# Expert-row gather issued one block further ahead, and a looser ScalarE wait in the attention softmax with four row-sum columns

A Trainium2 kernel in raw Bass, reviewed for correctness before it was run.

## The reference

~~~python
import math
import jax, jax.numpy as jnp
from jax import lax
import numpy as np
D_MODEL = 1024
BATCH = 1
SEQ = 1024
DEPTH = 1
GRID_W = 64
CTX_LEN = 256
MLA_HEADS = 8
QK_NOPE = 64
QK_ROPE = 32
V_DIM = 64
Q_LORA = 256
KV_LORA = 128
ROPE_AXIS = QK_ROPE // 2
ROPE_BASE = 10000.0
Q_BLOCK = 128
ATTN_SCALE = (QK_NOPE + QK_ROPE) ** -0.5
POOL_WINDOWS = (2, 4, 8, 16)
POOL_GROUP = 64
POOL_WIDTH = POOL_GROUP * len(POOL_WINDOWS)
CONV_WIDTH = 256
CONV_K = 31
MLA_WIDTH = MLA_HEADS * V_DIM
MIX_WIDTH = MLA_WIDTH + POOL_WIDTH + CONV_WIDTH
OFF_KV = Q_LORA
OFF_KR = OFF_KV + KV_LORA
OFF_POOL = OFF_KR + QK_ROPE
OFF_CONV = OFF_POOL + POOL_WIDTH
IN_COLS = OFF_CONV + 2 * CONV_WIDTH
N_EXPERTS = 32
TOP_K = 4
N_GROUPS = 4
TOPK_GROUPS = 2
D_EXPERT = 256
D_SHARED = 256
ROUTED_SCALE = 2.5
ALPHA = (2 * DEPTH) ** 0.25
BETA = (8 * DEPTH) ** -0.25
EPS = 1e-6
kernel_name = 'hybrid_mla_pool_conv_moe_dit'
def _layernorm(x, g=None, b=None):
    x32 = x.astype(jnp.float32)
    mu = jnp.mean(x32, axis=-1, keepdims=True)
    var = jnp.mean(jnp.square(x32 - mu), axis=-1, keepdims=True)
    y = (x32 - mu) * lax.rsqrt(var + EPS)
    if g is not None:
        y = y * g + b
    return y.astype(x.dtype)
def _rmsnorm(x, g):
    x32 = x.astype(jnp.float32)
    y = x32 * lax.rsqrt(jnp.mean(jnp.square(x32), axis=-1, keepdims=True) + EPS)
    return (y * g).astype(x.dtype)
def _modulate(z, shift, scale):
    return _layernorm(z) * (1.0 + scale) + shift
def _post_norm(z, y, gate, g, b):
    return _layernorm(ALPHA * z + gate * y, g, b)
def _axial_tables(row, col):
    inv = ROPE_BASE ** (-jnp.arange(0, ROPE_AXIS, 2, dtype=jnp.float32) / ROPE_AXIS)
    ang_r = row.astype(jnp.float32)[:, None] * inv
    ang_c = col.astype(jnp.float32)[:, None] * inv
    return (jnp.cos(ang_r), jnp.sin(ang_r), jnp.cos(ang_c), jnp.sin(ang_c))
def _rotate(x, cos, sin):
    x1, x2 = jnp.split(x, 2, axis=-1)
    return jnp.concatenate([x1 * cos - x2 * sin, x2 * cos + x1 * sin], axis=-1)
def _rope_2d(x, tabs):
    cr, sr, cc, sc = (t.astype(x.dtype) for t in tabs)
    return jnp.concatenate([_rotate(x[..., :ROPE_AXIS], cr, sr),
                            _rotate(x[..., ROPE_AXIS:], cc, sc)], axis=-1)
def _mla_q(q_c, q_norm_g, w_uq):
    b, n, _ = q_c.shape
    q = (_rmsnorm(q_c, q_norm_g) @ w_uq).reshape(b, n, MLA_HEADS, QK_NOPE + QK_ROPE)
    return q[..., :QK_NOPE], q[..., QK_NOPE:]
def _mla_kv(kv_c, k_rope, kv_norm_g, w_ukv):
    b, n, _ = kv_c.shape
    kv = (_rmsnorm(kv_c, kv_norm_g) @ w_ukv).reshape(b, n, MLA_HEADS, QK_NOPE + V_DIM)
    return kv[..., :QK_NOPE], kv[..., QK_NOPE:], k_rope
def _latent_attention(qn, qr_rot, qr_raw, kn_all, v_all, kr_ctx, kr_lat):
    b, n, h, _ = qn.shape
    nb = n // Q_BLOCK
    def blocks(t):
        return jnp.swapaxes(t.reshape(b, nb, Q_BLOCK, h, t.shape[-1]), 0, 1)
    def one_block(args):
        qn_b, qrr_b, qr0_b = args
        s_nope = jnp.einsum('bqhd,bkhd->bhqk', qn_b, kn_all)
        s_rope = jnp.concatenate([
            jnp.einsum('bqhr,bkr->bhqk', qr0_b, kr_ctx),
            jnp.einsum('bqhr,bkr->bhqk', qrr_b, kr_lat)],
            axis=-1)
        p = jax.nn.softmax((s_nope + s_rope).astype(jnp.float32) * ATTN_SCALE, axis=-1)
        return jnp.einsum('bhqk,bkhd->bqhd', p.astype(v_all.dtype), v_all)
    o = lax.map(one_block, (blocks(qn), blocks(qr_rot), blocks(qr_raw)))
    return jnp.swapaxes(o, 0, 1).reshape(b, n, h * V_DIM)
def _context_attention(qn, qr, kn, kr, v):
    b, n = qn.shape[:2]
    s = jnp.einsum('bqhd,bkhd->bhqk', qn, kn) + jnp.einsum('bqhr,bkr->bhqk', qr, kr)
    p = jax.nn.softmax(s.astype(jnp.float32) * ATTN_SCALE, axis=-1)
    return jnp.einsum('bhqk,bkhd->bqhd', p.astype(v.dtype), v).reshape(b, n, MLA_WIDTH)
def _multiscale_pool(u, pool_w, pool_scale):
    b, n, ch = u.shape
    u32 = u.astype(jnp.float32)
    cs = jnp.concatenate([jnp.zeros((b, 1, ch), jnp.float32), jnp.cumsum(u32, axis=1)], axis=1)
    t = jnp.arange(n)
    outs = []
    for gi, w in enumerate(POOL_WINDOWS):
        lo = w // 2
        hi = w - 1 - lo
        start = jnp.clip(t - lo, 0, n)
        end = jnp.clip(t + hi + 1, 0, n)
        seg = cs[..., gi * POOL_GROUP:(gi + 1) * POOL_GROUP]
        mean = (jnp.take(seg, end, axis=1) - jnp.take(seg, start, axis=1)) / \
            (end - start).astype(jnp.float32)[None, :, None]
        diff = (mean - u32[..., gi * POOL_GROUP:(gi + 1) * POOL_GROUP]).astype(u.dtype)
        outs.append(diff @ pool_w[gi])
    return jnp.concatenate(outs, axis=-1) * pool_scale
def _conformer_conv(u2, conv_dw, conv_b, conv_ln_g, conv_ln_b, conv_pw):
    a, g = jnp.split(u2, 2, axis=-1)
    u = a * jax.nn.sigmoid(g)
    y = lax.conv_general_dilated(
        u, conv_dw[:, None, :], window_strides=(1,),
        padding=[(CONV_K // 2, CONV_K // 2)],
        dimension_numbers=('NWC', 'WIO', 'NWC'),
        feature_group_count=CONV_WIDTH) + conv_b
    y = jax.nn.silu(_layernorm(y, conv_ln_g, conv_ln_b))
    return y @ conv_pw
def _mix_out(att, p, pool_w, pool_scale, conv_dw, conv_b, conv_ln_g, conv_ln_b, conv_pw, w_out):
    pool = _multiscale_pool(p[..., OFF_POOL:OFF_CONV], pool_w, pool_scale)
    conv = _conformer_conv(p[..., OFF_CONV:], conv_dw, conv_b, conv_ln_g, conv_ln_b, conv_pw)
    return jnp.concatenate([att, pool, conv], axis=-1) @ w_out
def _swiglu(t, wg, wu, wd):
    return (jax.nn.silu(t @ wg) * (t @ wu)) @ wd
def _moe(h, router_w, router_bias, exp_wg, exp_wu, exp_wd, sh_wg, sh_wu, sh_wd):
    shape = h.shape
    t = h.reshape(-1, shape[-1])
    scores = jax.nn.sigmoid((t @ router_w).astype(jnp.float32))
    sel = scores + router_bias
    grp = sel.reshape(-1, N_GROUPS, N_EXPERTS // N_GROUPS)
    gscore = jnp.sum(lax.top_k(grp, 2)[0], axis=-1)
    _, gidx = lax.top_k(gscore, TOPK_GROUPS)
    gmask = jnp.sum(jax.nn.one_hot(gidx, N_GROUPS), axis=1) > 0
    emask = jnp.repeat(gmask, N_EXPERTS // N_GROUPS, axis=-1)
    _, eidx = lax.top_k(jnp.where(emask, sel, -jnp.inf), TOP_K)
    w = jnp.take_along_axis(scores, eidx, axis=-1)
    w = w / jnp.sum(w, axis=-1, keepdims=True) * ROUTED_SCALE
    gates = jnp.einsum('tk,tke->te', w, jax.nn.one_hot(eidx, N_EXPERTS)).astype(t.dtype)
    def add_expert(acc, xs):
        g_e, wg_e, wu_e, wd_e = xs
        return acc + g_e[:, None] * _swiglu(t, wg_e, wu_e, wd_e), None
    out, _ = lax.scan(add_expert, _swiglu(t, sh_wg, sh_wu, sh_wd),
                      (gates.T, exp_wg, exp_wu, exp_wd))
    return out.reshape(shape)
def setup_inputs(seed: int = 0) -> dict:
    key = jax.random.key(seed)
    ks = iter(jax.random.split(key, 40))
    L = DEPTH
    def nrm(shape, scale=1.0):
        return jax.random.normal(next(ks), shape, jnp.float32) * scale
    def gain(shape):
        return 1.0 + nrm(shape, 0.02)
    return {
        'x': nrm((BATCH, SEQ, D_MODEL)),
        'c': nrm((BATCH, D_MODEL)),
        'ctx': nrm((BATCH, CTX_LEN, D_MODEL)),
        'c_ctx': nrm((D_MODEL,)),
        'ada_w': nrm((L, D_MODEL, 6 * D_MODEL), 0.5 * D_MODEL ** -0.5),
        'ada_b': nrm((L, 6 * D_MODEL), 0.02),
        'w_in': nrm((L, D_MODEL, IN_COLS), D_MODEL ** -0.5),
        'q_norm_g': gain((L, Q_LORA)),
        'w_uq': nrm((L, Q_LORA, MLA_HEADS * (QK_NOPE + QK_ROPE)), Q_LORA ** -0.5),
        'kv_norm_g': gain((L, KV_LORA)),
        'w_ukv': nrm((L, KV_LORA, MLA_HEADS * (QK_NOPE + V_DIM)), KV_LORA ** -0.5),
        'pool_w': nrm((L, len(POOL_WINDOWS), POOL_GROUP, POOL_GROUP), POOL_GROUP ** -0.5),
        'pool_scale': gain((L, POOL_WIDTH)),
        'conv_dw': nrm((L, CONV_K, CONV_WIDTH), CONV_K ** -0.5),
        'conv_b': nrm((L, CONV_WIDTH), 0.02),
        'conv_ln_g': gain((L, CONV_WIDTH)),
        'conv_ln_b': nrm((L, CONV_WIDTH), 0.02),
        'conv_pw': nrm((L, CONV_WIDTH, CONV_WIDTH), CONV_WIDTH ** -0.5),
        'w_out': nrm((L, MIX_WIDTH, D_MODEL), BETA * MIX_WIDTH ** -0.5),
        'ln1_g': gain((L, D_MODEL)),
        'ln1_b': nrm((L, D_MODEL), 0.02),
        'router_w': nrm((L, D_MODEL, N_EXPERTS), D_MODEL ** -0.5),
        'router_bias': nrm((L, N_EXPERTS), 0.01),
        'exp_wg': nrm((L, N_EXPERTS, D_MODEL, D_EXPERT), D_MODEL ** -0.5),
        'exp_wu': nrm((L, N_EXPERTS, D_MODEL, D_EXPERT), D_MODEL ** -0.5),
        'exp_wd': nrm((L, N_EXPERTS, D_EXPERT, D_MODEL), BETA * D_EXPERT ** -0.5),
        'sh_wg': nrm((L, D_MODEL, D_SHARED), D_MODEL ** -0.5),
        'sh_wu': nrm((L, D_MODEL, D_SHARED), D_MODEL ** -0.5),
        'sh_wd': nrm((L, D_SHARED, D_MODEL), BETA * D_SHARED ** -0.5),
        'ln2_g': gain((L, D_MODEL)),
        'ln2_b': nrm((L, D_MODEL), 0.02),
    }
def reference(x, c, ctx, c_ctx, ada_w, ada_b, w_in, q_norm_g, w_uq, kv_norm_g, w_ukv,
              pool_w, pool_scale, conv_dw, conv_b, conv_ln_g, conv_ln_b, conv_pw, w_out,
              ln1_g, ln1_b, router_w, router_bias, exp_wg, exp_wu, exp_wd,
              sh_wg, sh_wu, sh_wd, ln2_g, ln2_b):
    n_lat = x.shape[1]
    n_rows = n_lat // GRID_W
    row = jnp.broadcast_to(jnp.arange(n_rows)[:, None], (n_rows, GRID_W)).reshape(-1)
    col = jnp.broadcast_to(jnp.arange(GRID_W)[None, :], (n_rows, GRID_W)).reshape(-1)
    tabs_k = _axial_tables(row, col)
    tabs_q = tuple(tb[:, None, :] for tb in tabs_k)
    zl, zc = x, ctx
    for l in range(DEPTH):
        last = l == DEPTH - 1
        mod_l = jnp.split((jax.nn.silu(c) @ ada_w[l] + ada_b[l])[:, None, :], 6, axis=-1)
        mod_c = jnp.split(jax.nn.silu(c_ctx) @ ada_w[l] + ada_b[l], 6, axis=-1)
        mix_p = (pool_w[l], pool_scale[l], conv_dw[l], conv_b[l], conv_ln_g[l],
                 conv_ln_b[l], conv_pw[l], w_out[l])
        moe_p = (router_w[l], router_bias[l], exp_wg[l], exp_wu[l], exp_wd[l],
                 sh_wg[l], sh_wu[l], sh_wd[l])
        pl = _modulate(zl, mod_l[0], mod_l[1]) @ w_in[l]
        hc = _modulate(zc, mod_c[0], mod_c[1])
        if last:
            pc_kv = hc @ w_in[l][:, OFF_KV:OFF_POOL]
        else:
            pc = hc @ w_in[l]
            pc_kv = pc[..., OFF_KV:OFF_POOL]
        kn_c, v_c, kr_c = _mla_kv(pc_kv[..., :KV_LORA], pc_kv[..., KV_LORA:],
                                  kv_norm_g[l], w_ukv[l])
        kn_l, v_l, kr_l = _mla_kv(pl[..., OFF_KV:OFF_KR], pl[..., OFF_KR:OFF_POOL],
                                  kv_norm_g[l], w_ukv[l])
        qn_l, qr_l = _mla_q(pl[..., :OFF_KV], q_norm_g[l], w_uq[l])
        att_l = _latent_attention(qn_l, _rope_2d(qr_l, tabs_q), qr_l,
                                  jnp.concatenate([kn_c, kn_l], axis=1),
                                  jnp.concatenate([v_c, v_l], axis=1),
                                  kr_c, _rope_2d(kr_l, tabs_k))
        zl = _post_norm(zl, _mix_out(att_l, pl, *mix_p), mod_l[2], ln1_g[l], ln1_b[l])
        zl = _post_norm(zl, _moe(_modulate(zl, mod_l[3], mod_l[4]), *moe_p),
                        mod_l[5], ln2_g[l], ln2_b[l])
        if not last:
            qn_c, qr_c = _mla_q(pc[..., :OFF_KV], q_norm_g[l], w_uq[l])
            att_c = _context_attention(qn_c, qr_c, kn_c, kr_c, v_c)
            zc = _post_norm(zc, _mix_out(att_c, pc, *mix_p), mod_c[2], ln1_g[l], ln1_b[l])
            zc = _post_norm(zc, _moe(_modulate(zc, mod_c[3], mod_c[4]), *moe_p),
                            mod_c[5], ln2_g[l], ln2_b[l])
    return zl
_drawn_inputs = setup_inputs
def setup_inputs(seed=0):
    import zlib
    import numpy as np
    out = dict(_drawn_inputs(seed))
    spreads = {}
    factors = {'ctx': 5.581,
     'c_ctx': 4.342,
     'q_norm_g': 8.0,
     'w_uq': 3.166,
     'kv_norm_g': 8.0,
     'pool_scale': 29.609,
     'conv_b': 7.883,
     'conv_ln_g': 110.221,
     'conv_ln_b': 87.567,
     'ln2_g': 25.817,
     'ln2_b': 23.949}
    for name, (base, spread) in spreads.items():
        noise = np.random.default_rng([zlib.crc32(name.encode()), seed]).standard_normal(out[name].shape)
        drawn = base * np.exp(spread * noise) if base else spread * noise
        out[name] = __import__('jax').numpy.asarray(drawn.astype(out[name].dtype))
    for name, factor in factors.items():
        out[name] = (out[name] * factor).astype(out[name].dtype)
    return out
~~~

## The kernel before

This version passed the check below.

Parts that the change does not touch are left out, as marked.

~~~python
from contextlib import ExitStack
import numpy as np
import concourse.bass as bass
from concourse import mybir
F32 = mybir.dt.float32
I32 = mybir.dt.int32
ALU = mybir.AluOpType
ACT = mybir.ActivationFunctionType
AX = mybir.AxisListType
P = 128
D = 1024
KD = D // P
LT, CT = 8, 2
NT = LT + CT
SEQ, CTX = LT * P, CT * P
KEYS = SEQ + CTX
GRID_W = 64
HEADS, NOPE, ROPE, VD = 8, 64, 32, 64
HD = NOPE + ROPE
QL, KVL = 256, 128
QKV = QL + KVL + ROPE
POOL_W = (2, 4, 8, 16)
PG = 64
CW = 256
TAPS = 31
CPAD = TAPS // 2
PPAD = max(POOL_W) // 2
IN_COLS = QKV + CW + 2 * CW
SCALE = float(HD) ** -0.5
ALPHA = 2.0 ** 0.25
EPS = 1e-6
E = 32
GROUPS, GE = 4, 8
TOPK = 4
FE = 256
ROUTED_SCALE = 2.5
BLOCKS = SEQ * TOPK // P + E
BIG = 1e30
R_C, R_CC, R_MOD1, R_MOD2 = 0, 8, 16, 32
R_PSC, R_CB, R_LG, R_LB, R_QG, R_KVG, R_DW = 48, 50, 52, 54, 56, 58, 59
N_ROWS = R_DW + 2 * TAPS
C_ID, C_TRI, C_WINV, C_EDGE, C_IOTA = 0, 128, 256, 258, 290
C_TOK, C_GT, C_GE, C_COS, C_SIN = 322, 330, 346, 362, 490
N_CONST = 618
def shape_constants():
    t = np.zeros((P, N_CONST), np.float32)
    t[:, C_ID:C_ID + P] = np.eye(P)
    t[:, C_TRI:C_TRI + P] = np.triu(np.ones((P, P)), 1)
    for j in range(2):
        for s in range(2):
            w = POOL_W[2 * j + s]
            rows = slice(PG * s, PG * (s + 1))
            t[rows, C_WINV + j] = 1.0 / w
            pos = np.concatenate([np.arange(PPAD), np.arange(SEQ - PPAD, SEQ)])
            lo, hi = w // 2, w - 1 - w // 2
            n = np.clip(pos + hi + 1, 0, SEQ) - np.clip(pos - lo, 0, SEQ)
            t[rows, C_EDGE + 16 * j:C_EDGE + 16 * (j + 1)] = w / n
    t[:, C_IOTA:C_IOTA + E] = np.arange(E) - E
    t[:, C_TOK:C_TOK + LT] = np.arange(P)[:, None] + P * np.arange(LT)
    g, j = np.meshgrid(np.arange(GROUPS), np.arange(GROUPS), indexing="ij")
    t[:, C_GT:C_GT + 16] = (j > g).reshape(-1)
    t[:, C_GE:C_GE + 16] = (j < g).reshape(-1)
    axis = ROPE // 2
    inv = (np.float32(10000.0) ** (-np.arange(0, axis, 2, dtype=np.float32) / np.float32(axis))).astype(np.float32)
    tok = np.arange(SEQ)
    row, col = (tok // GRID_W).astype(np.float32), (tok % GRID_W).astype(np.float32)
    ang = np.concatenate([row[:, None] * inv, col[:, None] * inv], axis=1)
    for at, f in ((C_COS, np.cos), (C_SIN, np.sin)):
        t[:, at:at + 128] = f(ang).astype(np.float32).reshape(LT, P, 16).transpose(1, 0, 2).reshape(P, 128)
    return t
class Ring:
# ... lines 72 to 103 left out
UNITS = HEADS * LT
TAP_FIRST = 14
TAP_STEP = 42
# ... lines 107 to 117 left out
        steps[at] += [(("O", p, 0), "a"), (("O", p, 1), "b")]
    for n, at in ((0, 1), (1, 3), (2, 5), (3, 7)):
        steps[at].append((("pool", n // 2, n % 2), "b"))
    for s in range(4):
        steps[TAP_STEP + 1 + s].append((("y", s), "b"))
        steps[TAP_STEP + 9 + s].append((("yT", s // 2, s % 2), "a"))
    return steps
PREP_AT = {"q": (0, 1), "qraw": (3, 4), "qrot": (4, 5), "kn": (5, 6, 7)}
def prep_slots(h):
    out = [(("q", h, n), "b" if n else "a") for n in range(2)]
    out += [(("qraw", h, n), "a" if n else "b") for n in range(2)]
    out += [(("qrot", h, n), "a" if n else "b") for n in range(2)]
    out += [(("kn", h, n), "ab"[n % 2]) for n in range(3)]
    return out
def build(nc, x, c, ctx, c_ctx, ada_w, ada_b, w_in, q_norm_g, w_uq, kv_norm_g, w_ukv, pool_w,
          pool_scale, conv_dw, conv_b, conv_ln_g, conv_ln_b, conv_pw, w_out, ln1_g, ln1_b,
          router_w, router_bias, exp_wg, exp_wu, exp_wd, sh_wg, sh_wu, sh_wd, ln2_g, ln2_b,
          const, zero_rows, list_fill, out):
    with ExitStack() as stack:
        def sb(name, shape, dt=F32):
            return stack.enter_context(nc.sbuf_tensor(name, shape, dt))
        def sem(name):
            return stack.enter_context(nc.semaphore(name))
        zn_dram = nc.dram_tensor("zn_rows", [SEQ + P, D], F32, kind="Internal").ap()
        acc_dram = nc.dram_tensor("acc_rows", [SEQ + P, D], F32, kind="Internal").ap()
        list_dram = nc.dram_tensor("slot_list", [(BLOCKS + 1) * P, 2], F32, kind="Internal").ap()
        LA, LB, LC, LD, LE, LF = 10240, 10240, 9472, 4864, 5184, 8192
        OA = 0
        OB = OA + LA
        OC = OB + LB
        OD = OC + LC
        OE = OD + LD
        OF = OE + LE
        arena = sb("arena", [P, OF + LF])
        def cut(at, n, *dims):
            v = arena[:, at:at + n]
            if len(dims) == 1:
                return v.rearrange("p (a b) -> p a b", a=dims[0])
            if len(dims) == 2:
                return v.rearrange("p (a b c) -> p a b c", a=dims[0], b=dims[1])
            return v
        xz = cut(OA, NT * D, NT)
        hT = cut(OB, KD * KEYS, KD)
        win = cut(OC, KD * IN_COLS, KD)
        ada = cut(OD, 2 * KD * 256, 2, KD)
        sig = cut(OA + 5120, 1024, 2)
        junk = cut(OA + 4608, 256)
        qkv = cut(OE, NT * QKV, NT)
        c_wide = cut(OE + NT * QKV, D, KD)
        qcT = cut(OF, 2 * SEQ, 2)
        kvT = cut(OF + 2048, KEYS)
# ... lines 169 to 176 left out
        KT = cut(OB, 2 * KEYS, 2)
        QT = cut(OB + 2560, 4 * SEQ, 2, 2)
        probs = cut(OB + 6656, 2 * KEYS, 2)
        Opair = [cut(OC + 8192, SEQ, LT), cut(OB + 9216, SEQ, LT)]
        wout = cut(OC, KD * D, KD)
        probsT = cut(OD, 2 * KEYS, 2, NT)
        qraw = cut(OD + 2560, 2 * LT * HD, 2, LT)
        qrot = cut(OD + 4096, LT * HD, LT)
        V = cut(OE, NT * HEADS * VD, NT)
        ytok = cut(OF + 5888, LT * CW, LT)
        z1 = cut(OB, LT * D, LT)
        ln_rows = cut(OB + LT * D, 2 * D, 2)
        slot0 = OD
        zst = cut(OD + 6144, 2 * D, 2)
        ztmp = cut(OD + 8192, D)
        silS = cut(OD + 9216, 512)
        hmS = cut(OA + 8192, 2 * 512, 2)
        h2T = cut(OF, KD * SEQ, KD)
        slots = [slot0, OA, OC + 2048, OF]
        wg = [cut(s, 2048, KD) for s in slots]
        wu = [cut(s + 2048, 2048, KD) for s in slots]
        wd = [cut(s + 4096, 2048, 2) for s in slots]
        xe = cut(OA + 6144, D)
        xeT = cut(OA + 7168, D, KD)
        ye = cut(OA + 8192, D)
        hmE = cut(OA + 9216, 256, 2)
        silE = cut(OA + 9472, 256, 2)
        ln2_rows = cut(OC, 2 * D, 2)
        chosen = cut(OA + 6144, TOPK * LT * E, TOPK, LT)
        score = cut(OA + 7168, LT * E, LT)
        sel = cut(OA + 7424, LT * E, LT)
        rt = cut(OA + 7680, LT * E, LT)
        member = cut(OA + 7936, LT * E, LT)
        small = cut(OB + LT * D, 512, 16)
        nb_tab = sb("nb_tab", [P, 2 * E + 1], I32)
        slot_i = sb("slot_i", [P, TOPK, LT], I32)
        payload = sb("payload", [P, TOPK, LT, 2])
        lists = arena[0:BLOCKS + 1, OD + 9728:OD + 9728 + 2 * P].rearrange("b (p w) -> b p w", w=2)
        ids = sb("ids", [P, BLOCKS + 1], I32)
        wts = sb("wts", [P, BLOCKS + 1])
        id_in, id_out, w_now = sb("id_in", [P, 1], I32), sb("id_out", [P, 1], I32), sb("w_now", [P, 1])
        rw = sb("rw", [P, KD, E])
        rb = sb("rb", [P, E])
        pw = cut(OD + 6144, 2 * CW, 2)
        cst = sb("cst", [P, N_CONST])
        rows = sb("rows", [P, P])
        col = sb("col", [P, N_ROWS])
        sc = sb("sc", [P, 16])
        mod1 = sb("mod1", [P, 2, KD, 2])
        mod2 = sb("mod2", [P, 2, KD])
        gates = sb("gates", [P, 2, D])
        stats = sb("stats", [P, 2, 6])
        mv = sb("mv", [P, NT, 2])
        rstd = sb("rstd", [P, NT])
        ssq = sb("ssq", [P, NT, 2])
        rq = sb("rq", [P, NT, 2])
        mhalf = sb("mhalf", [P, 2 * NT])
        rtmp = sb("rtmp", [P, 4, 128])
        nmax = sb("nmax", [P, 4])
        rsum = sb("rsum", [P, 2])
        rinv = sb("rinv", [P, 2])
        bdiag = sb("bdiag", [P, 2, P])
        mark = sb("mark", [P, 2])
        ones_t = rtmp[:, 0, :]
        psum = stack.enter_context(nc.psum_tensor("psum", [P, 8 * 512], F32))
        def bank(b, n=512, at=0):
            return psum[:, b * 512 + at:b * 512 + at + n]
        ident = cst[:, C_ID:C_ID + P]
        ring, groups = stage1_jobs()
        slots_at = attention_slots()
        consts_in, rows_in, x_in = sem("consts_in"), sem("rows_in"), [sem(f"x_in{g}") for g in range(3)]
        ada_in = [sem("ada_in0"), sem("ada_in1")]
        win_in, win2_in, gates_in, wq_in, wout_in = sem("win_in"), sem("win2_in"), sem("gates_in"), sem("wq_in"), sem("wout_in")
        job_done = sem("job_done")
        emptied = {"act": sem("emptied_act"), "dve": sem("emptied_dve")}
        ada_used = sem("ada_used")
        mod_sum = sem("mod_sum")
        mod_ready = sem("mod_ready")
        silu_ready, wide_ready = sem("silu_ready"), sem("wide_ready")
        var_ready, rstd_ready, z_ready = sem("var_ready"), sem("rstd_ready"), sem("z_ready")
        ssq_ready, rq_ready, lat_ready = sem("ssq_ready"), sem("rq_ready"), sem("lat_ready")
        kr_ready = sem("kr_ready")
        dve_step, act_step, pool_step = sem("dve_step"), sem("act_step"), sem("pool_step")
        pads_ready, zeros_ready, diag_in = sem("pads_ready"), sem("zeros_ready"), sem("diag_in")
        pdif_ready = sem("pdif_ready")
        scores_ready, nmax_ready, probs_ready = sem("scores_ready"), sem("nmax_ready"), sem("probs_ready")
        filled = {"a": sem("filled_a"), "b": sem("filled_b")}
        cleared = {"a": sem("cleared_a"), "b": sem("cleared_b")}
        O_ready, O_kept = sem("O_ready"), sem("O_kept")
        rope_ready = sem("rope_ready")
        conv_ready, ytok_ready = sem("conv_ready"), sem("ytok_ready")
        stored = sem("stored")
        SLOT_BANK = {"a": 5, "b": 6}
# ... lines 270 to 288 left out
        ADA_PIECES = [("col", 0, q) for q in range(8)] + [("gate", m, q) for m in range(2) for q in range(4)] \
# ... lines 290 to 295 left out
        RV = lambda v, n: v.rearrange("(r q) -> r q", q=P)
# ... lines 297 to 309 left out
        weights_in = [sem(f"weights_in{n}") for n in range(4)]
        gathered, xT_done, xT_act, xT_dve = (sem(n) for n in ("gathered", "xT_done", "xT_act", "xT_dve"))
        eup_done, esil, ehm, edown, y_ready, scattered, w_ready = (
            sem(n) for n in ("eup_done", "esil", "ehm", "edown", "y_ready", "scattered", "w_ready"))
        id_step = sem("id_step")
        acc_in = [sem(f"acc_in{t}") for t in range(LT)]
        var5, rstd5, norm5, final_ready = (sem(n) for n in ("var5", "rstd5", "norm5", "final_ready"))
        HALVES = [slice(0, 512), slice(512, D)]
        def stage3_loads(sp):
# ... lines 319 to 321 left out
            sp.dma_start(acc_dram[SEQ:SEQ + P, :], zero_rows).then_inc(fills_in, 16)
            sp.dma_start(list_dram.rearrange("(b p) w -> b (p w)", p=P), list_fill).then_inc(fills_in, 16)
            for b in "ab":
                sp.wait_ge(filled[b], n_slots[b])
            sp.wait_ge(probs_ready, UNITS)
            sp.dma_start(pw, conv_pw.rearrange("(k p) f -> p k f", p=P)).then_inc(pw_in, 16)
            for t in range(LT):
# ... lines 329 to 354 left out
            sp.wait_ge(fills_in, 48)
            sp.dma_start(lists.rearrange("b p w -> b (p w)"),
                         list_dram.rearrange("(b p) w -> b (p w)", p=P)).then_inc(lists_in, 16)
            with sp.Fori(1, E // 4) as g:
                for s in range(4):
                    before = sp.value_load(nb_tab[0:1, bass.ds(E + 4 * (g - 1) + s + 1, 1)], min_val=1, max_val=BLOCKS)
                    sp.wait_ge(edown, before)
                    expert(4 * g + s, (s + 1) % 4)
            total = sp.value_load(nb_tab[0:1, 2 * E:2 * E + 1], min_val=1, max_val=BLOCKS)
            sp.wait_ge(scattered, total * 16 + 16)
            for t in range(LT):
                sp.dma_start(z1[:, t, :], acc_dram[t * P:(t + 1) * P, :]).then_inc(acc_in[t], 16)
# ... lines 367 to 370 left out
        def stage3_tensor(pe):
# ... lines 372 to 425 left out
            shared_up(0, 0)
            shared_up(0, 1)
            shared_down(0)
            pe.wait_ge(down_used, 8)
            turn(LT - 1)
            pe.wait_ge(misc_in, 32)
            pe.wait_ge(zT_kept, LT)
            for i in range(LT):
                for k in range(KD):
                    mm = nc.tensor.matmul(bank(7, E, i * E), h2T[:, k, i * P:(i + 1) * P], rw[:, k, :],
                                          start=k == 0, stop=k == KD - 1)
            mm.then_inc(logits_done, 1)
            shared_up(1, 0)
            pe.wait_ge(member_ready, 1)
            tri, ones = cst[:, C_TRI:C_TRI + P], ones_t[:, :]
            for i in range(LT):
                for j in range(i + 1):
                    nc.tensor.matmul(bank(7, E, i * E), tri if j == i else ones, member[:, j, :], start=j == 0, stop=j == i)
            for j in range(LT):
                mm = nc.tensor.matmul(bank(7, E, LT * E), ones, member[:, j, :], start=j == 0, stop=j == LT - 1)
            mm.then_inc(pos_done, 1)
            shared_up(1, 1)
            shared_down(1)
            pe.wait_ge(lists_in, 16)
            pe.wait_ge(down_used, 16)
            nb = BLOCKS + 1
            for m in range(2):
                mm = nc.tensor.transpose(bank(5 + m, nb), lists[:, :, m], ident[0:nb, 0:nb])
            mm.then_inc(listsT_done, 1)
            def turn_rows():
                for k in range(KD):
                    mm = nc.tensor.transpose(bank(2 + k // 4, P, (k % 4) * P), xe[:, k * P:(k + 1) * P], ident)
                mm.then_inc(xT_done, 1)
            pe.wait_ge(gathered, 16)
            turn_rows()
            with pe.Fori(0, E // 4) as g:
                for s in range(4):
                    slot = (s + 1) % 4
                    pe.wait_ge(weights_in[slot], g * 48 + 48)
                    n = pe.value_load(nb_tab[0:1, bass.ds(4 * g + s, 1)], min_val=1, max_val=LT)
                    first = pe.value_load(nb_tab[0:1, bass.ds(E + 4 * g + s, 1)], min_val=0, max_val=BLOCKS - 1)
                    with pe.Fori(0, n) as j:
                        pe.wait_ge(xT_act, first + j + 1)
                        pe.wait_ge(xT_dve, first + j + 1)
                        for f in range(2):
                            for m, w in ((0, wg[slot]), (1, wu[slot])):
                                for k in range(KD):
                                    mm = nc.tensor.matmul(bank(f, P, m * P), w[:, k, f * P:(f + 1) * P], xeT[:, k, :],
                                                          start=k == 0, stop=k == KD - 1)
                            mm.then_inc(eup_done, 1)
                        pe.wait_ge(gathered, (first + j) * 16 + 32)
                        turn_rows()
                        for k in range(2):
# ... lines 479 to 483 left out
        def stage3_scalar(act):
# ... lines 485 to 492 left out
            def keep_turn(i):
                act.wait_ge(zT_done, i + 1)
                for k in range(KD):
                    ins = nc.scalar.activation(h2T[:, k, i * P:(i + 1) * P], bank(5 + k // 4, P, (k % 4) * P), ACT.Identity,
                                               bias=mod2[:, 0, k:k + 1], scale=mod2[:, 1, k:k + 1])
                ins.then_inc(zT_kept, 1)
            def gate(n):
# ... lines 500 to 511 left out
            def keep_rows():
                for k in range(4, KD):
                    ins = nc.scalar.activation(xeT[:, k, :], bank(3, P, (k - 4) * P), ACT.Identity,
                                               bias=mod2[:, 0, k:k + 1], scale=mod2[:, 1, k:k + 1])
                ins.then_inc(xT_act, 1)
            act.wait_ge(ids_ready, 1)
            total = act.value_load(nb_tab[0:1, 2 * E:2 * E + 1], min_val=1, max_val=BLOCKS)
            act.wait_ge(xT_done, 1)
            keep_rows()
            with act.Fori(0, total) as b:
                for f in range(2):
                    act.wait_ge(eup_done, b * 2 + f + 1)
                    nc.scalar.activation(silE[:, f, :], bank(f, P), ACT.Silu).then_inc(esil, 1)
                act.wait_ge(xT_done, b + 2)
                keep_rows()
        def stage3_vector(dve, then):
# ... lines 528 to 567 left out
            V = nc.vector
            tt, ts, stt, red = V.tensor_tensor, V.tensor_scalar, V.scalar_tensor_tensor, V.tensor_reduce
            S = lambda n: small[:, n, :]
# ... lines 571 to 616 left out
            then(red(S8(6), S(5).rearrange("p (k t) -> p t k", k=TOPK), AX.X, ALU.add))
            then(V.reciprocal(S8(6, 1), S8(6)))
            then(ts(S8(6, 1), S8(6, 1), ROUTED_SCALE, None, ALU.mult))
            then(tt(payload[:, :, :, 1], S(5).rearrange("p (k t) -> p k t", k=TOPK),
                    S8(6, 1).unsqueeze(1).to_broadcast([P, TOPK, LT]), ALU.mult))
            then(V.tensor_copy(payload[:, :, :, 0], cst[:, C_TOK:C_TOK + LT].unsqueeze(1).to_broadcast([P, TOPK, LT])))
            hidden(1, 0)
            dve.wait_ge(pos_done, 1)
            si = small[:, 7, :].bitcast(I32)
            then(ts(si, bank(7, E, LT * E), float(P - 1), None, ALU.add))
            then(ts(si, si, 7, None, ALU.logical_shift_right))
            then(ts(nb_tab[:, 0:E], si, 1, None, ALU.max))
            then(V.tensor_copy(S(8), nb_tab[:, 0:E]))
            then(V.tensor_copy(S(9), S(8)))
            a, b = 9, 10
            for d in (1, 2, 4, 8, 16):
                then(V.tensor_copy(S(b)[:, 0:d], S(a)[:, 0:d]))
                then(tt(S(b)[:, d:E], S(a)[:, d:E], S(a)[:, 0:E - d], ALU.add))
                a, b = b, a
            then(V.tensor_copy(nb_tab[:, 2 * E:2 * E + 1], S(a)[:, E - 1:E]))
            then(tt(S(11), S(a), S(8), ALU.subtract))
            then(V.tensor_copy(nb_tab[:, E:2 * E], S(11)))
            then(stt(sel, S(11).unsqueeze(1).to_broadcast([P, LT, E]), float(P),
                     bank(7, LT * E).rearrange("p (t e) -> p t e", e=E), ALU.mult, ALU.add))
            for k in range(TOPK):
                then(tt(rt, chosen[:, k], sel, ALU.mult))
                then(red(S8(12, k), rt, AX.X, ALU.add))
            V.tensor_copy(slot_i[:, :, :].rearrange("p k t -> p (k t)"), S(12)).then_inc(slots_ready, 1)
            hidden(1, 1)
            start_sums(1)
            dve.wait_ge(listsT_done, 1)
            nb = BLOCKS + 1
            then(V.tensor_copy(ids[:, :], bank(5, nb)))
            V.tensor_copy(wts[:, :], bank(6, nb)).then_inc(ids_ready, 1)
            def keep_rows():
                for k in range(4):
                    ins = nc.vector.tensor_scalar(xeT[:, k, :], bank(2, P, k * P), mod2[:, 1, k:k + 1], mod2[:, 0, k:k + 1],
                                                  ALU.mult, ALU.add)
                ins.then_inc(xT_dve, 1)
            total = dve.value_load(nb_tab[0:1, 2 * E:2 * E + 1], min_val=1, max_val=BLOCKS)
            dve.wait_ge(ids_ready, 1)
            dve.wait_ge(xT_done, 1)
            keep_rows()
            V.memset(w_now[:, :], 0.0).then_inc(y_ready, 1)
            with dve.Fori(0, total) as b:
                dve.wait_ge(y_ready, b + 1)
                V.tensor_copy(w_now[:, :], wts[:, bass.ds(b, 1)]).then_inc(w_ready, 1)
                for f in range(2):
                    dve.wait_ge(esil, b * 2 + f + 1)
                    tt(hmE[:, f, :], bank(f, P, P), silE[:, f, :], ALU.mult).then_inc(ehm, 1)
                dve.wait_ge(xT_done, b + 2)
                keep_rows()
                dve.wait_ge(edown, b + 1)
                dve.wait_ge(scattered, b * 16 + 16)
                dve.wait_ge(w_ready, b + 1)
                for h in range(2):
                    ins = stt(ye[:, HALVES[h]], bank(4 + h), w_now[:, 0:1], gates[:, 1, HALVES[h]], ALU.mult, ALU.mult)
# ... lines 674 to 690 left out
        def stage3_gpsimd(pool, then):
# ... lines 692 to 702 left out
                nc.gpsimd.tensor_tensor(z, z, ln_rows[:, 1, :], ALU.add).then_inc(gain3, 1)
                pool.wait_ge(var3, 2 * i + 2)
                inv_root1(i).then_inc(rstd3, 1)
            pool.wait_ge(slots_ready, 1)
            pool.wait_ge(fills_in, 48)
            for k in range(TOPK):
                for t in range(LT):
                    nc.gpsimd.indirect_dma_start(
                        out=list_dram, out_offset=bass.IndirectOffsetOnAxis(ap=slot_i[:, k, t:t + 1], axis=0),
                        in_=payload[:, k, t, :], in_offset=None).then_inc(listed, 16)
            def carry(n):
                nc.gpsimd.tensor_tensor(mark[:, n:n + 1], ones_t[:, 0:1], ones_t[:, 0:1], ALU.mult)
            def fetch():
                nc.gpsimd.indirect_dma_start(
                    out=xe, out_offset=None, in_=zn_dram,
                    in_offset=bass.IndirectOffsetOnAxis(ap=id_in[:, 0:1], axis=0)).then_inc(gathered, 16)
            pool.wait_ge(ids_ready, 1)
            pool.wait_ge(zn_out[0], 64)
            pool.wait_ge(zn_out[1], 64)
            pool.wait_ge(acc_out, 16 * LT)
            nc.gpsimd.dma_start(acc_dram[SEQ:SEQ + P, :], zero_rows).then_inc(scattered, 16)
            total = pool.value_load(nb_tab[0:1, 2 * E:2 * E + 1], min_val=1, max_val=BLOCKS)
            nc.gpsimd.tensor_copy(id_in[:, :], ids[:, 0:1]).then_inc(id_step, 1)
            pool.wait_ge(id_step, 1)
            fetch()
            with pool.Fori(0, total) as b:
                pool.wait_ge(xT_done, b + 1)
                pool.wait_ge(gathered, b * 16 + 16)
                nc.gpsimd.tensor_copy(id_in[:, :], ids[:, bass.ds(b + 1, 1)]).then_inc(id_step, 1)
                pool.wait_ge(id_step, b * 2 + 2)
                carry(0)
                fetch()
                pool.wait_ge(scattered, b * 16 + 16)
                nc.gpsimd.tensor_copy(id_out[:, :], ids[:, bass.ds(b, 1)]).then_inc(id_step, 1)
                pool.wait_ge(id_step, b * 2 + 3)
                pool.wait_ge(y_ready, b + 2)
                carry(1)
                nc.gpsimd.indirect_dma_start(
                    out=acc_dram, out_offset=bass.IndirectOffsetOnAxis(ap=id_out[:, 0:1], axis=0),
                    in_=ye, in_offset=None, compute_op=ALU.add).then_inc(scattered, 16)
            pool.wait_ge(ln2_in, 32)
            for i in range(LT):
                pool.wait_ge(var5, i + 1)
                inv_root1(i).then_inc(rstd5, 1)
                if i >= 1:
                    pool.wait_ge(norm5, i)
                    z = z1[:, i - 1, :]
                    nc.gpsimd.tensor_tensor(z, z, ln2_rows[:, 1, :], ALU.add).then_inc(final_ready, 1)
            pool.wait_ge(norm5, LT)
            z = z1[:, LT - 1, :]
            nc.gpsimd.tensor_tensor(z, z, ln2_rows[:, 1, :], ALU.add).then_inc(final_ready, 1)
        @block.sync
        def _(sp):
            sp.dma_start(cst[:, :], const).then_inc(consts_in, 16)
            for at, n, src in ((R_C, 8, c[0]), (R_CC, 8, c_ctx), (R_MOD1, 16, ada_b[0:2 * D]),
                               (R_MOD2, 16, ada_b[3 * D:5 * D]), (R_PSC, 2, pool_scale), (R_CB, 2, conv_b),
                               (R_LG, 2, conv_ln_g), (R_LB, 2, conv_ln_b), (R_QG, 2, q_norm_g), (R_KVG, 1, kv_norm_g)):
                sp.dma_start(rows[at:at + n, :], RV(src, n)).then_inc(rows_in, 16)
            sp.dma_start(rows[R_DW:R_DW + 2 * TAPS, :],
                         conv_dw.rearrange("t (h q) -> (t h) q", q=P)).then_inc(rows_in, 16)
            sp.dma_start(xz[:, 0:CT, :], ctx[0].rearrange("(t p) d -> p t d", p=P)).then_inc(x_in[0], 16)
            for g in (1, 2):
                a = (g - 1) * 4
                sp.dma_start(xz[:, CT + a:CT + a + 4, :],
                             x[0, a * P:(a + 4) * P].rearrange("(t p) d -> p t d", p=P)).then_inc(x_in[g], 16)
            def ada_piece(n):
# ... lines 769 to 796 left out
        def _(pe):
# ... lines 798 to 892 left out
            def slot(name, b):
# ... lines 894 to 899 left out
                if kind == "P":
                    _, i, part = name
                    if part == 0:
                        pe.wait_ge(probs_ready, i + 1)
                    for t in range(4 * part, min(4 * part + 4, NT)):
                        mm = nc.tensor.transpose(o[:, (t - 4 * part) * P:(t - 4 * part + 1) * P],
# ... lines 906 to 926 left out
                elif kind == "O":
                    _, p, n = name
                    pe.wait_ge(O_kept, 2 * LT * (p + 1))
                    for t in range(4):
                        mm = nc.tensor.transpose(o[:, t * P:(t + 1) * P], Opair[p % 2][:, 4 * n + t, :], ident)
# ... lines 932 to 955 left out
            def scores(i):
# ... lines 957 to 961 left out
                if i >= 2:
                    pe.wait_ge(probs_ready, i - 1)
                qs = slice(qt * P, (qt + 1) * P)
                lat = 0 if i % 2 == 0 else 3
# ... lines 966 to 968 left out
                if i >= 1:
                    pe.wait_ge(probs_ready, i)
                nc.tensor.matmul(bank(2, 256, 256 * (i % 2)), QT[0:HD, h % 2, 0, qs], KT[0:HD, h % 2, 0:CTX],
                                 start=True, stop=True).then_inc(scores_ready, 1)
            def values(i):
# ... lines 974 to 976 left out
                if i >= 1:
                    pe.wait_ge(O_kept, i)
                for t in range(NT):
                    key = (t + CT) % NT if i % 2 == 0 else t
# ... lines 981 to 998 left out
        def _(act):
# ... lines 1000 to 1002 left out
            for name, e in ring.jobs:
# ... lines 1004 to 1012 left out
                if kind == "hT":
# ... lines 1014 to 1016 left out
                    ins = nc.scalar.activation(hT[:, k, a * P:z * P], b[:, 0:(z - a) * P], ACT.Identity,
                                               bias=mod1[:, 0, k, w:w + 1], scale=mod1[:, 1, k, w:w + 1])
                elif kind == "qkv":
                    i = name[1]
# ... lines 1021 to 1032 left out
                elif kind == "qcT":
                    _, c_, m = name
                    ins = nc.scalar.activation(qcT[:, c_, 512 * m:512 * (m + 1)], b, ACT.Copy, scale=col[:, R_QG + c_:R_QG + c_ + 1])
                elif kind == "kvT":
                    a, z = groups[name[1]]
                    ins = nc.scalar.activation(kvT[:, a * P:z * P], b[:, 0:(z - a) * P], ACT.Copy, scale=col[:, R_KVG:R_KVG + 1])
                elif kind == "V":
                    ins = nc.scalar.copy(V[:, name[1], :], b)
                ins.then_inc(emptied["act"], 1)
                if name == ("qkv", NT - 2):
                    count = 0
                    act.wait_ge(zeros_ready, 1)
                    for i in range(NT):
                        job_emptied(act, ("qkv", i))
                        for m, lo, w in ((0, 0, QL), (1, QL, KVL)):
# ... lines 1048 to 1051 left out
                            nc.scalar.activation(junk[:, 0:w], qkv[:, i, lo:lo + w], ACT.Square,
                                                 accum_out=ssq[:, i, m:m + 1]).then_inc(ssq_ready, 1)
                            count += 1
            def evac(name, b):
# ... lines 1056 to 1073 left out
                    ins = nc.scalar.copy(QT[0:HD, h % 2, int(kind == "qrot"), 512 * m:512 * (m + 1)], o[0:HD, :])
                elif kind == "kn":
                    _, h, m = name
                    w = min(512, KEYS - 512 * m)
                    ins = nc.scalar.copy(KT[0:NOPE, h % 2, 512 * m:512 * m + w], o[0:NOPE, 0:w])
                elif kind == "O":
                    _, p, m = name
                    if p == 0 and m == 0:
                        act.wait_ge(pdif_ready, 2)
                    ins = nc.scalar.copy(mixT[:, p, 512 * m:512 * (m + 1)], o)
                elif kind == "yT":
                    _, j, m = name
                    ins = nc.scalar.activation(yconv[:, j, 512 * m:512 * (m + 1)], o, ACT.Identity,
                                               bias=col[:, R_LB + j:R_LB + j + 1], scale=col[:, R_LG + j:R_LG + j + 1])
                ins.then_inc(cleared[b], 1)
            for name, b in prep_slots(0):
                if b == "a":
                    evac(name, b)
            def exp(i):
                act.wait_ge(nmax_ready, i + 1)
                if i >= 2:
                    b, n = slot_no[("P", i - 2, 2)]
                    act.wait_ge(filled[b], n)
                    b, n = slot_no[("P", i - 2, 1)]
                    act.wait_ge(filled[b], n)
                    act.wait_ge(O_kept, i - 1)
                at = KEYS * (i % 2)
                nc.scalar.activation(probs[:, i % 2, :], psum[:, at:at + KEYS], ACT.Exp, bias=nmax[:, 2 + i % 2:3 + i % 2],
                                     scale=SCALE, accum_out=rsum[:, i % 2:i % 2 + 1]).then_inc(probs_ready, 1)
            for i, named in enumerate(slots_at):
                mine = [s for s in named if s[1] == "a"]
                for s in mine:
                    if s[0][0] == "P" and s[0][2] == 0:
                        evac(*s)
                if i < UNITS:
                    exp(i)
                for s in mine:
                    if not (s[0][0] == "P" and s[0][2] == 0):
                        evac(*s)
            stage3_scalar(act)
        @block.vector
        def _(dve):
            steps = [0]
            def then(ins):
                chain(dve, dve_step, steps, ins)
            dve.wait_ge(consts_in, 16)
            dve.wait_ge(job_done, 1)
            nc.vector.tensor_copy(col[:, :], bank(0, N_ROWS)).then_inc(emptied["dve"], 1)
            n_z = 0
            for g, (a, b) in enumerate(groups):
                dve.wait_ge(x_in[g], 16)
                for t in range(a, b):
                    for s in range(2):
                        then(nc.vector.bn_stats(stats[:, s, :], xz[:, t, s * 512:(s + 1) * 512]))
# ... lines 1128 to 1245 left out
                    _, j, m = name
                    ins = nc.vector.tensor_scalar(mixT[:, 4 + j, 512 * m:512 * (m + 1)], o, col[:, R_PSC + j:R_PSC + j + 1], None, ALU.mult)
                elif kind == "y":
                    s = name[1]
                    ins = nc.vector.tensor_copy(ytok[:, 2 * s:2 * s + 2, :].rearrange("p t c -> p (t c)"), o)
                ins.then_inc(cleared[b], 1)
            for name, b in prep_slots(0):
                if b == "b":
                    evac(name, b)
            for i, named in enumerate(slots_at):
                if i < UNITS:
                    dve.wait_ge(scores_ready, i + 1)
                    at = KEYS * (i % 2)
                    m = i % 2
                    if i >= 2:
                        dve.wait_ge(probs_ready, i - 1)
                    then(nc.vector.tensor_reduce(nmax[:, m:m + 1], psum[:, at:at + KEYS], AX.X, ALU.max))
                    nc.vector.tensor_scalar(nmax[:, 2 + m:3 + m], nmax[:, m:m + 1], -SCALE, None, ALU.mult).then_inc(nmax_ready, 1)
                for s in named:
                    if s[1] == "b" and s[0][0] == "P":
                        evac(*s)
                if 2 <= i < UNITS + 2:
                    u = i - 2
                    h, qt, m = u // LT, u % LT, u % 2
                    dve.wait_ge(probs_ready, u + 1)
                    then(nc.vector.reciprocal(rinv[:, m:m + 1], rsum[:, m:m + 1]))
                    dve.wait_ge(O_ready, u + 1)
                    if h % 2 == 0 and h >= 4 and qt == 0:
                        slot_cleared(dve, ("O", h // 2 - 2, 0))
                        slot_cleared(dve, ("O", h // 2 - 2, 1))
                    nc.vector.tensor_scalar(Opair[(h // 2) % 2][:, qt, VD * (h % 2):VD * (h % 2 + 1)], bank(7, VD),
                                            rinv[:, m:m + 1], None, ALU.mult).then_inc(O_kept, 1)
                for s in named:
                    if s[1] == "b" and s[0][0] != "P":
                        evac(*s)
                if i < TAP_STEP:
                    want = TAP_FIRST + (2 * TAPS - TAP_FIRST) * (i + 1) // TAP_STEP
                    while taps[0] < want:
                        tap()
                if TAP_STEP + 4 < i <= TAP_STEP + 4 + 4:
                    s = i - TAP_STEP - 5
                    slot_cleared(dve, ("y", s))
                    for t in (2 * s, 2 * s + 1):
                        then(nc.vector.bn_stats(stats[:, 0, :], ytok[:, t, :]))
                        nc.vector.bn_aggr(mv[:, t, :], stats[:, 0, :]).then_inc(var_ready, 1)
                        dve.wait_ge(var_ready, NT + t + 1)
                    if s == 3:
                        dve.wait_ge(rstd_ready, 4)
                        for t in range(LT):
                            nc.vector.tensor_scalar(ytok[:, t, :], ytok[:, t, :], mv[:, t, 0:1], rstd[:, t:t + 1],
                                                    ALU.subtract, ALU.mult).then_inc(ytok_ready, 1)
            stage3_vector(dve, then)
        @block.gpsimd
        def _(pool):
            steps = [0]
            def then(ins):
                chain(pool, pool_step, steps, ins)
            def inv_root(dst, src, scale):
                then(nc.gpsimd.tensor_scalar(dst, src, scale, EPS, ALU.mult, ALU.add))
                return nc.gpsimd.tensor_tensor(dst, dst, mhalf_like(dst), ALU.pow)
            def mhalf_like(dst):
# ... lines 1307 to 1358 left out
            W = SEQ + 2 * PPAD
# ... lines 1360 to 1375 left out
                e = cst[:, C_EDGE + 16 * j:C_EDGE + 16 * (j + 1)]
                then(nc.gpsimd.tensor_tensor(pdif[:, j, 0:PPAD], pdif[:, j, 0:PPAD], e[:, 0:PPAD], ALU.mult))
                then(nc.gpsimd.tensor_tensor(pdif[:, j, SEQ - PPAD:SEQ], pdif[:, j, SEQ - PPAD:SEQ], e[:, PPAD:16], ALU.mult))
                nc.gpsimd.tensor_tensor(pdif[:, j, :], pdif[:, j, :], upool[:, j, PPAD:PPAD + SEQ], ALU.subtract)\
                    .then_inc(pdif_ready, 1)
            for h in range(1, HEADS):
                rope_q(h)
                if h == (TAP_STEP + 8) // LT:
                    pool.wait_ge(var_ready, NT + LT)
                    inv_root(rstd[:, 0:LT], mv[:, 0:LT, 1], 1.0).then_inc(rstd_ready, 1)
            stage3_gpsimd(pool, then)
NAMES = ("x", "c", "ctx", "c_ctx", "ada_w", "ada_b", "w_in", "q_norm_g", "w_uq", "kv_norm_g", "w_ukv", "pool_w",
         "pool_scale", "conv_dw", "conv_b", "conv_ln_g", "conv_ln_b", "conv_pw", "w_out", "ln1_g", "ln1_b",
         "router_w", "router_bias", "exp_wg", "exp_wu", "exp_wd", "sh_wg", "sh_wu", "sh_wd", "ln2_g", "ln2_b")
LAYERED = NAMES[4:]
def kernel(**inputs):
    from concourse import bacc
    from concourse.bass_utils import run_bass_kernel_spmd
    nc = bacc.Bacc("TRN2", target_bir_lowering=False, num_devices=1)
    arrays = {}
    for name in NAMES:
        a = np.asarray(inputs[name])
        arrays[name] = np.ascontiguousarray(a[0] if name in LAYERED else a)
    arrays["const"] = shape_constants()
    arrays["zero_rows"] = np.zeros((P, D), np.float32)
    fill = np.zeros((BLOCKS + 1, P, 2), np.float32)
    fill[:, :, 0] = SEQ + np.arange(P)
    arrays["list_fill"] = fill.reshape(BLOCKS + 1, 2 * P)
    args = {n: nc.dram_tensor("in_" + n, a.shape, F32, kind="ExternalInput").ap() for n, a in arrays.items()}
    out = nc.dram_tensor("out_rows", (1, SEQ, D), F32, kind="ExternalOutput").ap()
    build(nc, out=out, **args)
    r = run_bass_kernel_spmd(nc, [{"in_" + n: a for n, a in arrays.items()}], core_ids=[0])
    return r.results[0]["out_rows"]
~~~

## The change

The expert loop should find its next block of token rows already in SBUF. GpSimd therefore issues the first two gathers before the loop and, in trip `b`, gathers block `b + 2` as soon as TensorE has transposed block `b + 1`; the slot list, its fill and the id tables grow by one padding block to match. In attention, the exponential of unit `i` no longer waits for unit `i - 2` to be normalised. The row sums rotate over four columns, so ScalarE waits only for unit `i - 4`.

~~~diff
--- before.py
+++ after.py
@@ -139,9 +139,9 @@
         def sem(name):
             return stack.enter_context(nc.semaphore(name))
         zn_dram = nc.dram_tensor("zn_rows", [SEQ + P, D], F32, kind="Internal").ap()
         acc_dram = nc.dram_tensor("acc_rows", [SEQ + P, D], F32, kind="Internal").ap()
-        list_dram = nc.dram_tensor("slot_list", [(BLOCKS + 1) * P, 2], F32, kind="Internal").ap()
+        list_dram = nc.dram_tensor("slot_list", [(BLOCKS + 2) * P, 2], F32, kind="Internal").ap()
         LA, LB, LC, LD, LE, LF = 10240, 10240, 9472, 4864, 5184, 8192
         OA = 0
         OB = OA + LA
         OC = OB + LB
@@ -210,11 +210,11 @@
         small = cut(OB + LT * D, 512, 16)
         nb_tab = sb("nb_tab", [P, 2 * E + 1], I32)
         slot_i = sb("slot_i", [P, TOPK, LT], I32)
         payload = sb("payload", [P, TOPK, LT, 2])
-        lists = arena[0:BLOCKS + 1, OD + 9728:OD + 9728 + 2 * P].rearrange("b (p w) -> b p w", w=2)
-        ids = sb("ids", [P, BLOCKS + 1], I32)
-        wts = sb("wts", [P, BLOCKS + 1])
+        lists = arena[0:BLOCKS + 2, OD + 9728:OD + 9728 + 2 * P].rearrange("b (p w) -> b p w", w=2)
+        ids = sb("ids", [P, BLOCKS + 2], I32)
+        wts = sb("wts", [P, BLOCKS + 2])
         id_in, id_out, w_now = sb("id_in", [P, 1], I32), sb("id_out", [P, 1], I32), sb("w_now", [P, 1])
         rw = sb("rw", [P, KD, E])
         rb = sb("rb", [P, E])
         pw = cut(OD + 6144, 2 * CW, 2)
@@ -232,9 +232,9 @@
         rq = sb("rq", [P, NT, 2])
         mhalf = sb("mhalf", [P, 2 * NT])
         rtmp = sb("rtmp", [P, 4, 128])
         nmax = sb("nmax", [P, 4])
-        rsum = sb("rsum", [P, 2])
+        rsum = sb("rsum", [P, 4])
         rinv = sb("rinv", [P, 2])
         bdiag = sb("bdiag", [P, 2, P])
         mark = sb("mark", [P, 2])
         ones_t = rtmp[:, 0, :]
@@ -447,9 +447,9 @@
             shared_up(1, 1)
             shared_down(1)
             pe.wait_ge(lists_in, 16)
             pe.wait_ge(down_used, 16)
-            nb = BLOCKS + 1
+            nb = BLOCKS + 2
             for m in range(2):
                 mm = nc.tensor.transpose(bank(5 + m, nb), lists[:, :, m], ident[0:nb, 0:nb])
             mm.then_inc(listsT_done, 1)
             def turn_rows():
@@ -644,9 +644,9 @@
             V.tensor_copy(slot_i[:, :, :].rearrange("p k t -> p (k t)"), S(12)).then_inc(slots_ready, 1)
             hidden(1, 1)
             start_sums(1)
             dve.wait_ge(listsT_done, 1)
-            nb = BLOCKS + 1
+            nb = BLOCKS + 2
             then(V.tensor_copy(ids[:, :], bank(5, nb)))
             V.tensor_copy(wts[:, :], bank(6, nb)).then_inc(ids_ready, 1)
             def keep_rows():
                 for k in range(4):
@@ -724,23 +724,30 @@
             total = pool.value_load(nb_tab[0:1, 2 * E:2 * E + 1], min_val=1, max_val=BLOCKS)
             nc.gpsimd.tensor_copy(id_in[:, :], ids[:, 0:1]).then_inc(id_step, 1)
             pool.wait_ge(id_step, 1)
             fetch()
+            pool.wait_ge(xT_done, 1)
+            pool.wait_ge(gathered, 16)
+            nc.gpsimd.tensor_copy(id_in[:, :], ids[:, 1:2]).then_inc(id_step, 1)
+            pool.wait_ge(id_step, 2)
+            fetch()
             with pool.Fori(0, total) as b:
-                pool.wait_ge(xT_done, b + 1)
-                pool.wait_ge(gathered, b * 16 + 16)
-                nc.gpsimd.tensor_copy(id_in[:, :], ids[:, bass.ds(b + 1, 1)]).then_inc(id_step, 1)
-                pool.wait_ge(id_step, b * 2 + 2)
+                pool.wait_ge(xT_done, b + 2)
+                pool.wait_ge(gathered, b * 16 + 32)
+                nc.gpsimd.tensor_copy(id_in[:, :], ids[:, bass.ds(b + 2, 1)]).then_inc(id_step, 1)
+                pool.wait_ge(id_step, b * 2 + 3)
                 carry(0)
                 fetch()
                 pool.wait_ge(scattered, b * 16 + 16)
                 nc.gpsimd.tensor_copy(id_out[:, :], ids[:, bass.ds(b, 1)]).then_inc(id_step, 1)
-                pool.wait_ge(id_step, b * 2 + 3)
+                pool.wait_ge(id_step, b * 2 + 4)
                 pool.wait_ge(y_ready, b + 2)
                 carry(1)
                 nc.gpsimd.indirect_dma_start(
                     out=acc_dram, out_offset=bass.IndirectOffsetOnAxis(ap=id_out[:, 0:1], axis=0),
                     in_=ye, in_offset=None, compute_op=ALU.add).then_inc(scattered, 16)
+            pool.wait_ge(gathered, total * 16 + 32)
+            carry(0)
             pool.wait_ge(ln2_in, 32)
             for i in range(LT):
                 pool.wait_ge(var5, i + 1)
                 inv_root1(i).then_inc(rstd5, 1)
@@ -1095,12 +1102,13 @@
                     b, n = slot_no[("P", i - 2, 2)]
                     act.wait_ge(filled[b], n)
                     b, n = slot_no[("P", i - 2, 1)]
                     act.wait_ge(filled[b], n)
-                    act.wait_ge(O_kept, i - 1)
+                if i >= 4:
+                    act.wait_ge(O_kept, i - 3)
                 at = KEYS * (i % 2)
                 nc.scalar.activation(probs[:, i % 2, :], psum[:, at:at + KEYS], ACT.Exp, bias=nmax[:, 2 + i % 2:3 + i % 2],
-                                     scale=SCALE, accum_out=rsum[:, i % 2:i % 2 + 1]).then_inc(probs_ready, 1)
+                                     scale=SCALE, accum_out=rsum[:, i % 4:i % 4 + 1]).then_inc(probs_ready, 1)
             for i, named in enumerate(slots_at):
                 mine = [s for s in named if s[1] == "a"]
                 for s in mine:
                     if s[0][0] == "P" and s[0][2] == 0:
@@ -1267,9 +1275,9 @@
                 if 2 <= i < UNITS + 2:
                     u = i - 2
                     h, qt, m = u // LT, u % LT, u % 2
                     dve.wait_ge(probs_ready, u + 1)
-                    then(nc.vector.reciprocal(rinv[:, m:m + 1], rsum[:, m:m + 1]))
+                    then(nc.vector.reciprocal(rinv[:, m:m + 1], rsum[:, u % 4:u % 4 + 1]))
                     dve.wait_ge(O_ready, u + 1)
                     if h % 2 == 0 and h >= 4 and qt == 0:
                         slot_cleared(dve, ("O", h // 2 - 2, 0))
                         slot_cleared(dve, ("O", h // 2 - 2, 1))
@@ -1397,11 +1405,11 @@
         a = np.asarray(inputs[name])
         arrays[name] = np.ascontiguousarray(a[0] if name in LAYERED else a)
     arrays["const"] = shape_constants()
     arrays["zero_rows"] = np.zeros((P, D), np.float32)
-    fill = np.zeros((BLOCKS + 1, P, 2), np.float32)
+    fill = np.zeros((BLOCKS + 2, P, 2), np.float32)
     fill[:, :, 0] = SEQ + np.arange(P)
-    arrays["list_fill"] = fill.reshape(BLOCKS + 1, 2 * P)
+    arrays["list_fill"] = fill.reshape(BLOCKS + 2, 2 * P)
     args = {n: nc.dram_tensor("in_" + n, a.shape, F32, kind="ExternalInput").ap() for n, a in arrays.items()}
     out = nc.dram_tensor("out_rows", (1, SEQ, D), F32, kind="ExternalOutput").ap()
     build(nc, out=out, **args)
     r = run_bass_kernel_spmd(nc, [{"in_" + n: a for n, a in arrays.items()}], core_ids=[0])
~~~

## The check

The check is the build for the chip, then a run in the instruction-level simulator with its race detector on. The run must end, and the outputs must be finite and agree with the reference within bounds. The ways it can end:

A. it passes
B. a data race: two accesses to the same memory (SBUF, PSUM or DRAM) that nothing orders, a PSUM bank conflict among them
C. a semaphore race: a wait that different increments can meet, or an increment or clear that is not ordered with a wait and can change what the wait sees
D. deadlock or hang: instructions wait on each other for ever, whether the build finds the cycle, the simulator stops, or the run times out
E. NaN or inf turns up in an output or on the way
F. wrong values: finite, but they differ from the reference by more than the check allows
G. a read of memory that was never written or still holds another tile's data, or an access out of bounds
H. the build refuses the kernel: no space, an operand or instruction that the hardware rules do not allow, or a check of the builder such as low-precision accumulation
I. the chip stops the program with an error

## The review, before the run

**Sizes.** `BLOCKS` is 1024*4/128 + 32 = 64, so the tables now have 66 blocks. `list_dram`, `lists`, `ids`, `wts`, both `nb` values and the host `fill` all agree. The largest index is `ids[:, bass.ds(b + 2, 1)]` at b = 63, column 65 of 66. The added block holds ids 1024..1151, inside the `SEQ + P` rows of `zn_dram`. The transpose uses 66 partitions and `ident[0:66, 0:66]`. `lists` ends at OD+9984 and starts where `silS` ends, so the extra partition meets no new neighbour. SBUF grows by at most 16 bytes per partition. The arena is 192768 bytes and the visible side tensors about 17.8 KB, which stays below 208 KiB.

**`gathered`.** Two prologue gathers and `total` loop gathers end at `total*16 + 32`, exactly the value awaited after the loop. In trip b, TensorE waits for `b*16 + 32`, meaning gathers 0..b+1. Gather b+2 is issued only after `xT_done` reaches b+2, which follows that wait. No later gather can fill an earlier count.

**`xT_done`.** TensorE turns block 0 before the loop and block b+1 in trip b, ending at total+1. The last GpSimd wait, b+2 at b = total-1, is also total+1.

**`xe`, one buffer.** Gather b+2 overwrites rows whose reader is `turn_rows` of block b+1, and `pool.wait_ge(xT_done, b + 2)` covers it. Prologue gather 1 waits for `xT_done` 1. The last gather, block total+1, has no reader; GpSimd waits for it before the final norm, and `z1` and `ln2_rows` lie elsewhere.

**`id_in`, `id_step`.** Each overwrite waits for the previous gather to land. The counts are 1 and 2, then 3 and 4 in trip 0, then 5 and 6; `b*2 + 3` and `b*2 + 4` match. The prologue gather without `carry` follows the same pattern as the first gather. The last `carry(0)` rewrites `mark` after an intervening `id_step` wait on the same engine.

**Deadlock.** TensorE turns block b+1 before the down matmuls of block b, and needs only gather b+1, issued in trip b-1 ahead of scatter b-1. GpSimd trip b needs that turn, then `y_ready` b+2. VectorE's y of block b needs scatter b-1, already issued. There is no cycle.

**Attention.** Removing `O_kept >= i - 1` could expose three things:
- `rsum`: exp(i) writes column i%4, last read by the reciprocal of unit i-4. `O_kept >= i - 3` means units 0..i-4 are finished, and VectorE reads `u % 4`. Units 0 to 3 use fresh columns.
- `probs[:, i % 2]`: the `filled` waits for parts 1 and 2 of unit i-2 remain, and ScalarE itself drained part 0 one step earlier.
- `probsT`: ScalarE's drain of P(i) overwrites what `values(i - 2)` read. The drain follows `filled`, which follows the P(i) transposes on TensorE. VectorE's `u = i - 2` implies that values of unit i-2 run at step i, one step before P(i). The Trainium skill page on TensorE says matmuls complete in program order, so this holds.

**PSUM.** Scores still wait on `probs_ready`, including the shared bank 2. An earlier exp(i) may overlap VectorE's reads of banks 6 and 7, but it reads only banks 0 to 4. `nmax` keeps its own guard. The wait is only weakened, so it adds no cycle there.

**End of attention.** The last O transposes wait for `O_kept` 64, and `sp` waits for every `filled` slot. Reuse of the V area does not depend on the removed wait.

**Numerics.** The arithmetic and the order of additions are unchanged.

The least trusted place is the loosened wait in `exp`, because part of the TensorE schedule and the `evac` body is not shown. The available lines close it.

A 86%, B 6%, C 2%, D 2%, E 0.5%, F 1.5%, G 1%, H 1%, I 0%

Forecast: A.

## The result

The version passed the check.

## Which parts matter

Each of these was run through the same check:

- the change without its part at lines 143 to 143 (from `list_dram = nc.dram_tensor("slot_list", [(BLOCKS + 1) * P, 2], F32, ki`) of the kernel before: was refused by the build ("AssertionError: in_.size() = 16896, out.size() = 16640 in_.shape = (66, 256), out.shape = (65, 256) /   line 1414, in kernel: build(nc, out=out, **args) /   line 761, in build: @block.sync")
- the change without its part at lines 728 to 737 (from `with pool.Fori(0, total) as b:`) of the kernel before: deadlocked ("DeadlockException: Deadlock detected! / simulate(): machine quiescent with 11 timeline(s) still parked — deadlock: /   core 0 I-334: parked on SemWait { wait: SyncWait { sync_type: semaphore, id: 217, ant_name: Some("final_ready"), wait_mode: sem_ge_imm, wait_value: Some(1), wait_reg: None }, receive_overhead_ns: 0 }")
- the change without its part at lines 743 to 1102 (from `pool.wait_ge(ln2_in, 32)`) of the kernel before: read memory that it had not written, or went out of bounds ("RuntimeError: Attempt to read data for sbuf tensor rsum (id: 32) accessed memory that's uninitialized")

## Why

The change has two independent pieces: a gather that runs one block further ahead, and a looser fence on the attention row sums. Each holds for reasons that can be counted.

**Gather count.** Two gathers before the loop and `total` inside it bring `gathered` to `total*16 + 32`. That is what `pool.wait_ge(gathered, total * 16 + 32)` asks for after the loop.

The run that kept the old loop but not the old ending decides this. One gather before the loop and `total` inside give `total*16 + 16`, which is 16 short. On GpSimd, that wait stands before every `final_ready` increment in code order. The run ended in a deadlock with a timeline parked on `final_ready` >= 1. The waiter's source line is not printed, so that GpSimd is the holder follows from the counts.

**One `xe` buffer.** Trip b waits for `xT_done` b+2 and only then gathers block b+2. That semaphore rises when TensorE has transposed block b+1, the previous contents of `xe`. TensorE waits for `gathered` b*16+32 before that transpose, so gather b+2 cannot lend its increments to an earlier wait. The prologue keeps the same rule with `pool.wait_ge(xT_done, 1)` and `pool.wait_ge(gathered, 16)`. Without the first of these, the second gather could overwrite block 0 while it is being transposed (not run).

**Index tile.** The prologue takes `id_step` to 1 and 2, and trip 0 to 3 and 4, matching `b*2 + 3` and `b*2 + 4`. Leaving the old constants in the new loop would let each wait pass one step early (not run).

**Tables.** Eight lines move from 65 to 66 blocks. With `list_dram` left at 65, the build refused: the input is (66, 256) and the output (65, 256).

At run time the extra block is slack. `nb_tab` holds the ceiling of count/128, at least 1, over 32 experts and 4096 slots. That sum stays below 64, so `total` is at most 63 and the highest column read, `total + 1`, is at most 64, which the old table had. The larger size covers the declared `max_val=BLOCKS`. Whether the old size would pass as a whole is not run.

**Row sums.** Exp(i) writes `rsum` column i%4, last read by the reciprocal of unit i-4. `act.wait_ge(O_kept, i - 3)` means units 0..i-4 have been normalised. VectorE reads `u % 4`, the same column rule.

The run with the old ScalarE code and the new VectorE code decides that writer and reader must agree. ScalarE wrote only columns 0 and 1, VectorE came to column 2 at u = 2, and the simulator refused an uninitialised read of `rsum`.

Two columns with the looser wait could have raced. At step i, VectorE computes the maximum of unit i before the reciprocal of unit i-2, so `nmax_ready` does not hold exp(i) back from the same column (not run).

**What the removed wait also touched.** `probs` keeps its `filled` waits on unit i-2. Exp reads PSUM banks 0 to 4, while VectorE's other work in this phase uses banks 6 and 7. The context half of scores in bank 2 still waits for `probs_ready`.

**Not settled.** No run removes the post-loop wait alone: it was removed only together with the ScalarE part, which failed first. No run tries a smaller `O_kept` value. The `probsT` argument leans on the slot order, part of which is not printed, so there the pass with the race detector on is the stronger evidence.

## On a chip

Nothing shown measures whether either piece saves time, since no timing from the simulator or a chip is printed. The earlier exponential may overlap VectorE's reads of PSUM banks 6 and 7 on a chip; the code puts the two in different banks, and the Trainium skill's PSUM page says accesses to different banks ran clean.

## The review in hindsight

The forecast was right. The step that decided the gather half was counting `gathered` to "exactly the value awaited after the loop". The deadlock with the old loop shows how exact that match must be: one gather fewer and the run never ends.

For attention, the decisive step was pairing "exp(i) writes column i%4" with "VectorE reads `u % 4`" and the value `i - 3`. The uninitialised read of `rsum` confirms that the two columns must agree; no run tests the value `i - 3`.

One bound was loose. "The largest index is `ids[:, bass.ds(b + 2, 1)]` at b = 63, column 65 of 66" takes `total` = 64 from the declared maximum. The ceiling arithmetic that fills `nb_tab` keeps `total` at 63 or less, so no column past 64 is read. The verdict was unaffected: the review's bound holds for every value that `max_val=BLOCKS` admits, and the run-time bound is one column tighter.

The review could also have closed the row-sum question a second way. VectorE issues the reciprocal of unit i-3 before the maximum of unit i, and exp(i) waits for that maximum through `nmax_ready`. This makes two columns the risky choice and four a comfortable one.

## What to carry to other kernels

When a prefetch is deepened by one, recount every semaphore on its path: increments before the loop, per trip, and the wait after it. A final wait that expects one more transfer than is issued hangs the kernel, as one run showed. When a buffer is rotated over more columns, check that writer and reader use the same modulus and that the reuse wait matches the new distance. A grown table must change in the DRAM tensor, the on-chip views and the host array together.
